# A change to a kernel

A Trainium2 kernel in raw Bass. Each change is traced through the code before it is run; then its result is given, and at the end why.

## The inputs

From the reference program:

~~~python
D_MODEL = 2048
BATCH = 1
SEQ = 256
DEPTH = 2
HEAD_DIM = 64
A_Q_HEADS = D_MODEL // (2 * HEAD_DIM)
A_KV_HEADS = 2
A_WINDOW = 128
B_HEADS = D_MODEL // (2 * HEAD_DIM)
C_HEADS = D_MODEL // HEAD_DIM
C_PAIRS = ((128, 1), (512, 4), (2048, 16))
BLOCK = 128
D_FF = ((8 * D_MODEL // 3 + 255) // 256) * 256
N_EVEN = (DEPTH + 1) // 2
N_ODD = DEPTH // 2
EVEN_IN = (A_Q_HEADS + 2 * A_KV_HEADS + 3 * B_HEADS) * HEAD_DIM
EVEN_OUT = (A_Q_HEADS + B_HEADS) * HEAD_DIM
ODD_IN = 3 * C_HEADS * HEAD_DIM
ODD_OUT = C_HEADS * HEAD_DIM
RMS_EPS = 1e-6
kernel_name = 'hybrid_swa_sink_stickbreak_dilated'
_drawn_inputs = setup_inputs
def setup_inputs(seed: int = 0) -> dict:
    key = jax.random.key(seed)
    ks = jax.random.split(key, 15)
    def normal(k, shape, scale):
        return jax.random.normal(k, shape, jnp.float32) * scale
    out_scale = (2.0 * DEPTH) ** -0.5
    return {
        'x': normal(ks[0], (BATCH, SEQ, D_MODEL), 1.0),
        'attn_norm': 1.0 + normal(ks[1], (DEPTH, D_MODEL), 0.1),
        'ffn_norm': 1.0 + normal(ks[2], (DEPTH, D_MODEL), 0.1),
        'even_w_in': normal(ks[3], (N_EVEN, D_MODEL, EVEN_IN), D_MODEL ** -0.5),
        'even_q_norm': 1.0 + normal(ks[4], (N_EVEN, HEAD_DIM), 0.1),
        'even_k_norm': 1.0 + normal(ks[5], (N_EVEN, HEAD_DIM), 0.1),
        'even_sinks': normal(ks[6], (N_EVEN, A_Q_HEADS), 0.5),
        'even_w_out': normal(ks[7], (N_EVEN, EVEN_OUT, D_MODEL), EVEN_OUT ** -0.5 * out_scale),
        'odd_w_in': normal(ks[8], (N_ODD, D_MODEL, ODD_IN), D_MODEL ** -0.5),
        'odd_q_norm': 1.0 + normal(ks[9], (N_ODD, HEAD_DIM), 0.1),
        'odd_k_norm': 1.0 + normal(ks[10], (N_ODD, HEAD_DIM), 0.1),
        'odd_w_out': normal(ks[11], (N_ODD, ODD_OUT, D_MODEL), ODD_OUT ** -0.5 * out_scale),
        'ffn_w_gate': normal(ks[12], (DEPTH, D_MODEL, D_FF), D_MODEL ** -0.5),
        'ffn_w_up': normal(ks[13], (DEPTH, D_MODEL, D_FF), D_MODEL ** -0.5),
        'ffn_w_down': normal(ks[14], (DEPTH, D_FF, D_MODEL), D_FF ** -0.5 * out_scale),
    }
def setup_inputs(seed=0):
    import zlib
    import numpy as np
    out = dict(_drawn_inputs(seed))
    spreads = {}
    factors = {'even_q_norm': 6.21,
     'even_k_norm': 5.646,
     'even_sinks': 23.683,
     'odd_q_norm': 4.162,
     'odd_k_norm': 4.096}
    for name, (base, spread) in spreads.items():
        noise = np.random.default_rng([zlib.crc32(name.encode()), seed]).standard_normal(out[name].shape)
        drawn = base * np.exp(spread * noise) if base else spread * noise
        out[name] = __import__('jax').numpy.asarray(drawn.astype(out[name].dtype))
    for name, factor in factors.items():
        out[name] = (out[name] * factor).astype(out[name].dtype)
    return out
~~~

## The kernel

This version passes the check below. Parts that the changes do not touch are left out, as marked.

~~~python
from contextlib import ExitStack, contextmanager
import numpy as np
import concourse.bass as bass
from concourse import mybir
F32 = mybir.dt.float32
F32R = mybir.dt.float32r
U16 = mybir.dt.uint16
ALU = mybir.AluOpType
ACT = mybir.ActivationFunctionType
AX_X = mybir.AxisListType.X
P = 128
HD = 64
GROUP = 8
NB = 512
CHUNK = 4 * NB
HALF = CHUNK // 2
RAW = 4
SPLIT = 4
AHEAD = 3
EPS = 1e-6
NEG = -1e30
S384 = 3 * P
BODY = ("seven", "eight", "eight", "seven", "eight", "eight", "eight", "eight")
PARTS = {"seven": ("two", "one", "sums_a", "sums_b"), "eight": ("pair", "pair")}
KINDS = tuple(kind for of in BODY for kind in PARTS[of])
FIRST_K = 4
SEVENS = tuple((FIRST_K + i) % len(BODY) for i, of in enumerate(BODY) if of == "seven")
def ends_of_use(body):
    at, out = 0, []
    for of in body:
# ... lines 31 to 38 left out
class Count:
    def __init__(self):
        self.c, self.per, self.i = 0, 0, None
    def past(self, n):
        return self.i is not None or self.c >= n
    def value(self, more=0, unit=1):
        at = (self.c + more) * unit
        return at if self.i is None else self.i * (self.per * unit) + at
    def slot(self, ring, more=0):
        assert self.per % ring == 0
        return (self.c + more) % ring
    def turn(self, ring, more=0, plus=0, unit=1):
        at = ((self.c + more) // ring + plus) * unit
        return at if self.i is None else self.i * (self.per // ring * unit) + at
class Counts:
    def __init__(self):
        self.half = Count()
        self.chunk = Count()
        self.made = Count()
        self.raw = Count()
# ... lines 59 to 64 stand in the diff
        self.xT = Count()
        self.rms = Count()
        self.norm = Count()
        self.qkT = Count()
        self.turn = Count()
        self.on_pe = Count()
        self.x_turn = Count()
        self.pair = Count()
        self.hT = Count()
        self.kt = Count()
        self.sets = [Count(), Count()]
# ... lines 76 to 82 stand in the diff
        with eng.Fori(0, rounds) as i:
            for v, k in every:
                v.i, v.per = (i, k) if k else (None, 0)
            yield i
            for (v, k), c in zip(every, start):
                assert v.c in (c, c + k), (v.c, c, k)
                v.i, v.c, v.per = None, c + rounds * k, 0
def steps_at(slots, k):
    at, pairs, lag = slots
# ... lines 92 to 115 left out
    for j, (at, merge) in enumerate(CHAINS_A):
# ... lines 117 to 119 left out
    at = 4 * g
# ... lines 121 to 131 left out
def make_constants(n_a, n_c):
# ... lines 133 to 149 left out
    bias = np.stack([np.float32(2.0 ** (-8.0 * (h + 1) / n)) * -np.maximum(dist, 0.0) + mask for h, n, mask in masked])
    bias = bias.reshape(len(masked) // 2, 2, P, S384).transpose(0, 2, 1, 3)
    return np.concatenate([v.astype(np.float32) for v in parts.values()], 1), \
        {n: v.shape[1] for n, v in parts.items()}, bias.astype(np.float32)
def decoder_kernel(nc, widths, x_in, attn_norm, ffn_norm, even_w_in, even_q_norm, even_k_norm, even_sinks,
# ... lines 155 to 157 left out
    FF = w_gate.shape[2]
    MT = SEQ // P
    KT = D // P
    JB = D // NB
    XQ = 3
    FB = FF // NB
# ... lines 164 to 169 left out
    OFF, at = {}, 0
# ... lines 171 to 178 left out
    with ExitStack() as ctx:
        def sb(name, shape, dt, stack=ctx):
            return stack.enter_context(nc.sbuf_tensor(name, shape, dt))
        def sem(name):
            return ctx.enter_context(nc.semaphore(name))
        sb("to_2k", [P, 480], F32)
        raw = sb("raw", [P, RAW, CHUNK], F32)
        w_hi = sb("w_hi", [P, SPLIT, HALF], F32R)
        w_lo = sb("w_lo", [P, SPLIT, HALF], F32R)
        xT_hi = sb("xT_hi", [P, KT, SEQ], F32R)
# ... lines 189 to 195 stand in the diff
            hT = sb("hT", [P, FK, SEQ], F32, s1)
            silu_g = sb("silu_g", [P, MT, NB], F32, s1)
            hid = sb("hid", [P, MT, NB], F32, s1)
            words = sb("words", [P, 2, MT, NB], U16, s1)
# ... lines 200 to 208 stand in the diff
        k_nat = sb("k_nat", [P, MT, NB], F32)
        v_nat = sb("v_nat", [P, MT, NB], F32)
        qT = sb("qT", [P, 4, SEQ], F32)
        kT = sb("kT", [P, 4, SEQ], F32)
# ... lines 213 to 215 left out
        s_buf = sb("s_buf", [P, 2, S384], F32)
        p_buf = sb("p_buf", [P, 2, S384], F32)
        t_buf = sb("t_buf", [P, 2, S384], F32)
        with ExitStack() as s3:
            p_words = sb("p_words", [P, 2, 2, 2, S384], U16, s3)
# ... lines 221 to 229 stand in the diff
        x_wordsT = (n_wordsT[:, :, :, :, :], q_wordsT)
        c = {n: sb(n, [P, w], F32) for n, w in widths.items()}
        ident = c["ident"]
        gains = sb("gains", [P, 2 * 2 * KT], F32)
# ... lines 234 to 248 left out
        work = [work_all[:, i, :] for i in range(4)]
        down_bank = [acc[0:2], acc[2:4], work[0:2], work[2:4]]
        one_g, six, five = acc[0], acc[2], acc[3]
# ... lines 252 to 257 stand in the diff
        first_loaded = sem("first_loaded")
        third_loaded = sem("third_loaded")
        zeros_made = sem("zeros_made")
# ... lines 261 to 266 left out
        lo_ready = sem("lo_ready")
# ... lines 268 to 274 left out
        xT_ready = sem("xT_ready")
# ... lines 276 to 336 left out
        def for_cut(t):
            return t[:, :].unsqueeze(1).unsqueeze(1).broadcast_to([P, 2, 2, P])
        def load_x(eng, j):
            eng.dma_start(x[:, :, j * NB:(j + 1) * NB],
                          x_in[0].rearrange("(m p) n -> p m n", p=P)[:, :, j * NB:(j + 1) * NB]
                          ).then_inc(x_loaded[j], 16)
        def taken_out(eng, n):
# ... lines 344 to 358 stand in the diff
            raw_halves = {"plain": 1, "pair": 1, "one": 2}.get(kind, 0)
# ... lines 360 to 365 stand in the diff
            n = Counts()
            e.n = n
            norm_a = e.norm_a
# ... lines 369 to 378 left out
            def norm_b(t):
                e.norm_b(t)
                n.norm.c += 1
            def qkT(src, dst, gain, gone=0):
# ... lines 383 to 390 left out
            def nat_words(src, plain=False):
# ... lines 392 to 416 left out
            def block(acc_set, src=(xT_hi, xT_lo), extra=None, first=False, added=None, then="plain"):
                x0 = n.xT.c // JB * JB if n.xT.c % JB else n.xT.c - JB
                for k in range(8):
                    half(hi=then if k + AHEAD >= 8 else "plain", lo=then if k + AHEAD - 1 >= 8 else "plain",
                         src=src, kts=(2 * k, 2 * k + 1), acc_set=acc_set, start=k == 0, stop=k == 7,
# ... lines 422 to 430 left out
            def rms(step):
# ... lines 432 to 451 left out
            def out_projection(gain, kind):
                src = (oT_hi, oT_lo)
# ... lines 454 to 488 left out
            def feed_forward(layer):
# ... lines 490 to 515 left out
                        e.hidden_turn()
                    if k == 7:
                        e.hidden(j)
                        n.hT.c += 1
# ... lines 520 to 527 stand in the diff
                    kinds = 2 * len(ks) * ("pair",) + ahead
                    for i in range(2 * len(ks)):
                        kt = 2 * ks[0] + i
                        half(hi=kinds[i + AHEAD], lo=kinds[i + AHEAD - 1], kt=kt, start=kt == 0, held=held and kt == 0,
                             first_sets=kt == 2 and not held, stop=stop and kt == KT - 1, direct_stop=not stop and kt == 2 * SEVENS[-1] - 1)
                        extra(i)
                def seven(f):
                    kinds = PARTS["seven"] + AHEAD * ("pair",)
                    for i in range(len(PARTS["seven"])):
                        last = f == len(SEVENS) - 1
                        if last and i == 2:
                            e.direct_out(1)
# ... lines 540 to 552 stand in the diff
                            e.hidden_turn()
                    def tail(i):
                        if i == 0:
# ... lines 556 to 562 stand in the diff
                    seven(1)
# ... lines 564 to 571 stand in the diff
                def last_chunk(i):
                    if i == 1:
                        e.hidden_words()
                    if i == 2:
# ... lines 576 to 586 left out
                def rows(at, tiles=4, start=False):
# ... lines 588 to 703 left out
        class Steps:
            def __init__(self, begin=nothing, first_tiles=nothing, second_high=nothing, second_turn=nothing, keep_busy=nothing, first_split=nothing, half=nothing, evacuate=nothing,
                         evacuate_kv=nothing, xT=nothing, norm_a=nothing, norm_b=nothing, qkT=nothing,
                         attend=nothing, partial=nothing, residual=nothing, down_residual=nothing,
                         squares=nothing, rms=nothing, gate=nothing, up=nothing, hidden_words=nothing,
                         hidden_turn=nothing, hidden=nothing, stage=nothing, nat_words=nothing,
                         nat_merge=nothing, nat_scale=nothing, key_merge=nothing,
                         x_words=nothing, x_merge=nothing, x_take=nothing,
                         x_forms=nothing, sums=nothing, direct_out=nothing, mix=nothing):
                self.n, self.begin, self.keep_busy, self.first_split = None, begin, keep_busy, first_split
                self.first_tiles, self.second_high, self.second_turn = first_tiles, second_high, second_turn
                self.half, self.evacuate, self.evacuate_kv, self.xT = half, evacuate, evacuate_kv, xT
                self.norm_a, self.norm_b, self.qkT, self.attend = norm_a, norm_b, qkT, attend
                self.partial, self.residual, self.down_residual = partial, residual, down_residual
                self.squares, self.rms = squares, rms
                self.gate, self.up, self.hidden, self.stage = gate, up, hidden, stage
                self.hidden_words, self.hidden_turn = hidden_words, hidden_turn
                self.nat_words, self.nat_merge, self.nat_scale = nat_words, nat_merge, nat_scale
                self.key_merge, self.x_words, self.x_merge, self.x_take = key_merge, x_words, x_merge, x_take
                self.x_forms, self.sums, self.direct_out, self.mix = x_forms, sums, direct_out, mix
        block = ctx.enter_context(nc.Block())
        @block.sync
        def _(sp):
            n = Counts()
            def chunk(src, tiles=None):
                if n.chunk.past(RAW):
                    sp.wait_ge(lo_ready, n.half.value(2 * (1 - RAW)))
                s = n.chunk.slot(RAW)
                dst = raw[:, s, :]
                if tiles:
                    dst = dst.rearrange("p (t n) -> p t n", t=tiles)
# ... lines 735 to 751 stand in the diff
                    chunk(wv[k][:, :, cols], 4)
                    if after and k in after:
                        after[k]()
            turned, turned_nat, turned_x = Count(), Count(), Count()
            def turn_nat():
                turned_nat.c += 1
                sp.wait_ge(n_split, turned_nat.c)
                if turned_nat.c > 1:
                    sp.wait_ge(n_merged, 2 * (turned_nat.c - 1))
                if turned_x.c:
                    sp.wait_ge(x_merged, 2 * turned_x.c)
                sp.dma_start_transpose(n_wordsT[:, :, :, :, :].rearrange("p w m t q -> p (w m t) q"),
                                       n_words.rearrange("p w m n -> p (w m n)")).then_inc(n_turned, 16)
            def turn_x(j):
                turned_x.c += 1
                sp.wait_ge(x_split, turned_x.c)
                if j < 2:
                    sp.wait_ge(n_merged, 2 * turned_nat.c)
                if turned_x.c > 2:
                    sp.wait_ge(x_merged, 2 * (turned_x.c - 2))
# ... lines 772 to 775 left out
            def turn_weights():
                turned.c += 1
                b = (turned.c - 1) % 2
                sp.wait_ge(p_split, turned.c)
                if turned.c > 2:
                    sp.wait_ge(pt_merged, 2 * (turned.c - 2))
# ... lines 782 to 786 left out
            def load_bias(s):
                if s >= 2:
                    sp.wait_ge(max_made, s - 1)
                sp.dma_start(bias[:, s % 2, :, :], bias_in[s]).then_inc(bias_loaded[s % 2], 16)
            def after(turns, chunks):
                return {k: turns[c] for k, c in chunks if c in turns}
            def out_projection(w, turns={}):
                for which in (range(3), [3]):
                    for j in range(JB):
                        first = 3 * j if len(which) == 3 else 12 + j
                        columns(w, slice(j * NB, (j + 1) * NB), which,
                                after(turns, [(k, first + i) for i, k in enumerate(which)]))
            def feed_forward(layer):
                columns(w_gate[layer], slice(0, NB), after={1: lambda: turn_x(0), 2: lambda: turn_x(1), 3: lambda: turn_x(2)})
                columns(w_up[layer], slice(0, NB))
# ... lines 802 to 815 stand in the diff
                for t in (FK - 4, FK - 3):
                    chunk(w_down[layer][t * P:(t + 1) * P, :])
                rest = w_down[layer][(FK - 2) * P:, :].rearrange("(t p) n -> p t n", p=P)
                for b in range(2):
                    chunk(rest[:, :, b * HALF:(b + 1) * HALF], 2)
            load_x(sp, 0)
            sp.dma_start(ident[:, :], consts[:, OFF["ident"]:OFF["ident"] + P]).then_inc(gain_loaded, 16)
            first = even_w_in[0].rearrange("(c t p) n -> c p t n", t=2, p=P)
            def half_load(h, loaded):
                sp.dma_start(raw[:, h // 2, (h % 2) * HALF:(h % 2 + 1) * HALF].rearrange("p (t n) -> p t n", t=2),
                             first[h][:, :, 0:NB]).then_inc(loaded, 16)
# ... lines 827 to 841 left out
            for name in BIG:
                sp.dma_start(c[name][:, :], consts[:, OFF[name]:OFF[name] + widths[name]]).then_inc(big_loaded, 16)
# ... lines 844 to 860 left out
            for j in range(JB):
                for m in range(MT):
                    sp.wait_ge(result_ready, j * MT + m + 1)
                    sp.dma_start(out[0, m * P:(m + 1) * P, j * NB:(j + 1) * NB],
                                 x[:, m, j * NB:(j + 1) * NB]).then_inc(stored, 16)
            sp.wait_ge(stored, 16 * JB * MT)
        @block.gpsimd
        def _(pool):
            def begin():
# ... lines 870 to 877 left out
                pool.dma_start(sinks[:, :], even_sinks[0:1, :].broadcast_to([P, NA])).then_inc(const_loaded, 16)
                pool.wait_ge(const_loaded, 16 * CONSTS)
            def rms():
                pool.wait_ge(msq_ready, e.n.rms.value(1))
                pool.tensor_tensor(rstd[:, :], msq[:, :], c["half"][:, 0:MT], ALU.pow).then_inc(rstd_ready, 1)
            def norm_b(t):
                pool.wait_ge(hsum_ready, e.n.norm.value(1))
                w = GROUP if t is k_dup else MT * GROUP
                pool.tensor_tensor(hrstd[:, 0:w], hsum[:, 0:w], c["half"][:, 0:w], ALU.pow).then_inc(hrstd_ready, 1)
            def nat_words(src, plain):
# ... lines 888 to 892 left out
                else:
                    pool.wait_ge(normed, n.norm.value())
                if n.turn.c:
                    pool.wait_ge(n_turned, 16 * n.turn.c)
                if n.x_turn.c:
                    pool.wait_ge(x_merged, 2 * n.x_turn.c)
                pairs = src[:, :, :].rearrange("p m n -> p (m n)").bitcast(U16).rearrange("p (n w) -> p n w", w=2)
# ... lines 900 to 906 stand in the diff
            def split(kind="plain"):
                n = e.n
                if n.made.i is None and n.made.c >= HALVES:
                    return
                s, r = n.made.slot(SPLIT), n.raw.slot(2 * RAW)
                if n.made.i is None and n.made.c in (0, 2):
                    act.wait_ge(third_loaded if n.made.c else first_loaded, 16)
                elif kind in ("plain", "pair", "two"):
                    act.wait_ge(raw_loaded[r // 2], n.raw.turn(2 * RAW, plus=1, unit=16))
# ... lines 916 to 925 stand in the diff
                for r, g in ((0, attn_norm), (2 * KT, ffn_norm)):
                    act.dma_start(s_buf[r:r + 2 * KT, 0, 0:P],
                                  g.rearrange("l (t p) -> (l t) p", p=P)).then_inc(gain_loaded, 16)
# ... lines 929 to 932 left out
            def evacuate(dst, acc_set, pairs):
                n = e.n
                act.wait_ge(half_used, n.half.value())
                act.wait_ge(rstd_ready, n.rms.value())
                if dst is v_nat:
                    act.wait_ge(o_done, n.pair.value(pairs))
                elif n.turn.c:
                    act.wait_ge(n_split, n.turn.c)
                    if n.x_turn.c:
                        act.wait_ge(x_merged, 2 * n.x_turn.c)
                elif n.qkT.past(1):
                    act.wait_ge(qkT_done, n.qkT.value())
# ... lines 945 to 947 left out
            def nat_merge(dst, w, turn, scored):
                if w == 0:
                    act.wait_ge(n_turned, 16 * turn)
# ... lines 951 to 956 left out
            def x_merge(j, turn):
                n, b = e.n, (turn - 1) % 2
                act.wait_ge(x_turned[b], 16 * ((turn + 1) // 2))
# ... lines 960 to 967 left out
            def x_take(gain, j, turn):
                b = (turn - 1) % 2
                act.wait_ge(x_merged, 2 * turn)
# ... lines 971 to 976 left out
            def nat_scale(by, turn):
                act.wait_ge(n_merged, 2 * turn)
# ... lines 979 to 1006 left out
            def squares(j, ready):
# ... lines 1008 to 1012 left out
                if n.rms.c or j:
                    act.wait_ge(sumsq_ready, n.rms.c * JB + j)
# ... lines 1015 to 1019 left out
            def qkT(src, dst, gain, gone):
                act.wait_ge(qkT_done, e.n.qkT.value(1))
# ... lines 1022 to 1031 left out
            def attend(what, j, gone, kind, kt0, slope, kv, scored=None):
# ... lines 1033 to 1036 left out
                if what == "hi":
# ... lines 1038 to 1040 left out
                    dst = oT_hi[:, bass.ds(kt0 + j, 1), :].rearrange("p a (m q) -> p (a m) q", m=MT)
                    act.activation(dst, out_banks(j), ACT.Copy).then_inc(ohi_ready, 1)
# ... lines 1043 to 1060 left out
                if what == "score":
# ... lines 1062 to 1064 left out
                    for b in range(2):
                        for m, (lo, hi) in enumerate(((0, P), (P, S384))):
                            last = act.activation(p_buf[:, b, lo:hi], s_buf[:, b, lo:hi], ACT.Exp,
                                                  bias=nmax[:, b, m:m + 1], accum_out=den[:, b, m:m + 1])
# ... lines 1069 to 1072 left out
                if (what, kind) == ("qk", "stick"):
# ... lines 1074 to 1080 left out
                    act.activation(s_buf[:, :, :], s_buf[:, :, :], ACT.Ln, bias=1.0).then_inc(log_ready, 1)
            def gate(acc_set, banks):
                n = e.n
                act.wait_ge(half_used, n.half.value())
                act.wait_ge(rstd_ready, n.rms.value())
                if n.sets[1].past(1):
                    act.wait_ge(acc_free[1], n.sets[1].value())
# ... lines 1088 to 1090 left out
            def x_forms(k):
                if k == 4:
                    act.wait_ge(form_made, 3 * e.n.ffn.value())
                    act.activation(form_hi[:, :, :, :], forms, ACT.Copy).then_inc(fhi_ready, 1)
            def direct_out(i):
                n = e.n
                if i == 0:
                    act.wait_ge(words_ready, n.hT.value(1))
                    act.wait_ge(acc_free[1], n.sets[1].value())
# ... lines 1100 to 1107 left out
            def mix(i):
                n = e.n
                if i == 0:
                    act.wait_ge(wordsT_loaded, n.hT.value(unit=16))
                    act.wait_ge(half_used, n.half.value(-1))
                    act.activation(shared[:, 0, :], one_g, ACT.Copy).then_inc(one_out, 1)
                if i in (2, 4):
                    m = i // 2 - 1
                    act.wait_ge(mixed, n.mix.value(unit=MT) + m + 1)
# ... lines 1117 to 1139 left out
        def _(dve):
            def split(kind="plain"):
                n = e.n
                if n.made.i is None and n.made.c >= HALVES:
# ... lines 1144 to 1167 stand in the diff
                if k == 0:
                    dve.wait_ge(xT_ready, n.xT.value())
                    for f, of in enumerate(SEVENS):
                        last = dve.tensor_tensor(xs_sum[:, f, :, :], xT_hi[:, 2 * of:2 * of + 2, :].bitcast(F32),
                                                 xT_lo[:, 2 * of:2 * of + 2, :].bitcast(F32), ALU.add)
# ... lines 1173 to 1178 left out
                if k == 2:
                    dve.wait_ge(form_made, 3 * done - 2)
                    dve.tensor_tensor(forms[:, :, 3, :], forms[:, :, 2, :], xs_sum[:, :, 1, P:SEQ], ALU.add).then_inc(form_made, 1)
                    dve.wait_ge(form_made, 3 * done - 1)
                    dve.tensor_tensor(forms[:, :, 0, :], xs_sum[:, :, 1, 0:P], forms[:, :, 3, :], ALU.subtract).then_inc(form_made, 1)
                if k == 5:
                    dve.wait_ge(fhi_ready, done)
                    dve.tensor_tensor(form_lo[:, :, :, :], forms, form_hi[:, :, :, :].bitcast(F32), ALU.subtract).then_inc(flo_ready, 1)
            def mix(i):
                n = e.n
                made, t = n.mix.value(unit=2), n.mix.value(unit=MT)
                if i == 1:
                    dve.wait_ge(half_used, n.half.value(-i - 1))
                    dve.wait_ge(direct_free, n.direct.value(unit=4))
                    dve.wait_ge(one_out, n.mix.value(1))
                    dve.tensor_tensor(shared[:, 0, :], shared[:, 0, :], six, ALU.subtract).then_inc(mix_made, 1)
                    dve.tensor_tensor(silu_g[:, 0, :], one_g, silu_g[:, 0, :], ALU.add).then_inc(mixed, 1)
                if i == 2:
                    dve.wait_ge(mix_made, made + 1)
                    dve.tensor_tensor(shared[:, 1, :], shared[:, 0, :], five, ALU.add).then_inc(mix_made, 1)
                if i == 3:
                    dve.wait_ge(mix_made, made + 2)
                    dve.tensor_tensor(silu_g[:, 1, :], shared[:, 1, :], silu_g[:, 1, :], ALU.add).then_inc(mixed, 1)
                if i == 5:
                    dve.tensor_tensor(hid[:, :, :], acc_all[:, 1:2, :].broadcast_to([P, MT, NB]), hid[:, :, :],
                                      ALU.add).then_inc(acc_free[1], 1)
                if i == 6:
                    dve.wait_ge(acc_free[1], n.sets[1].value(1))
                    dve.tensor_tensor(hid[:, :, :], hid[:, :, :], shared, ALU.subtract).then_inc(mix_two, 1)
                if i == 7:
                    dve.wait_ge(mix_two, n.mix.value(1))
# ... lines 1210 to 1215 left out
            def begin():
# ... lines 1217 to 1225 left out
            def nat_words(src, plain):
# ... lines 1227 to 1229 left out
                dve.wait_ge(normed, n.norm.value())
                if n.turn.c:
                    dve.wait_ge(n_turned, 16 * n.turn.c)
# ... lines 1233 to 1243 left out
            def key_merge(dst, w, turn, scored):
                if w == 0:
                    dve.wait_ge(n_turned, 16 * turn)
# ... lines 1247 to 1252 left out
            def x_words(j):
# ... lines 1254 to 1256 left out
                if j < 2:
                    dve.wait_ge(n_turned, 16 * n.turn.c)
# ... lines 1259 to 1264 left out
            def x_merge(j, turn):
                n, b = e.n, (turn - 1) % 2
                dve.wait_ge(x_turned[b], 16 * ((turn + 1) // 2))
# ... lines 1268 to 1273 left out
            def x_take(gain, j, turn):
                b = (turn - 1) % 2
                for t in range(4):
                    kt = 4 * j + t
                    if t % 2 == 0:
                        dve.wait_ge(xhi_ready, e.n.xT.value(unit=2) + t // 2 + 1)
# ... lines 1280 to 1284 left out
            def xT_low(gain, j, needs, pair):
                for t in range(0 if e.n.xT.c else 2, 4):
                    kt = 4 * j + t
                    if t % 2 == 0:
                        dve.wait_ge(xhi_ready, e.n.xT.value(unit=2) + t // 2 + 1)
# ... lines 1290 to 1294 left out
            def rms():
                k = e.n.rms.value(1)
                dve.wait_ge(sumsq_ready, k * JB)
                dve.tensor_reduce(msq[:, :], sumsq[:, :, :], AX_X, ALU.add).then_inc(sum_made, 1)
                dve.wait_ge(sum_made, k)
                dve.tensor_scalar(msq[:, :], msq[:, :], 1.0 / D, EPS, ALU.mult, ALU.add).then_inc(msq_ready, 1)
            def norm_a(t):
# ... lines 1302 to 1306 left out
                if e.n.turn.c:
                    dve.wait_ge(n_turned, 16 * e.n.turn.c)
                dve.tensor_tensor(sqv, v, v, ALU.mult).then_inc(sq_made, 1)
                dve.wait_ge(sq_made, k)
                dve.tensor_reduce(hsum[:, 0:w], sqv, AX_X, ALU.add).then_inc(hsum_made, 1)
                dve.wait_ge(hsum_made, k)
                dve.tensor_scalar(hsum[:, 0:w], hsum[:, 0:w], 1.0 / HD, EPS, ALU.mult, ALU.add).then_inc(hsum_ready, 1)
            def norm_b(t):
                v = heads_view(t)
                w = v.shape[1]
                dve.wait_ge(hrstd_ready, e.n.norm.value(1))
                dve.tensor_tensor(v, v, hrstd[:, 0:w].unsqueeze(2).broadcast_to([P, w, HD]),
                                  ALU.mult).then_inc(normed, 1)
            def attend(what, j, gone, kind, kt0, slope, kv, scored=None):
# ... lines 1321 to 1323 left out
                if what == "lo":
                    dve.wait_ge(ohi_ready, pair)
                    at = bass.ds(kt0 + j, 1)
                    halves = "p a (m q) -> p (a m) q"
# ... lines 1328 to 1331 left out
                if (what, kind) == ("mid", "stick"):
                    dve.wait_ge(mid_done, pair - NA // 2)
                    dve.wait_ge(o_done, n.pair.value(j))
                    dve.tensor_tensor(cut(score_banks(j)), cut(score_banks(j)), for_cut(c["b_mask"]),
                                      ALU.add).then_inc(s_ready, 1)
# ... lines 1337 to 1358 left out
                if (what, kind) == ("scale", "soft"):
                    dve.wait_ge(p_made, soft)
                    if kv is not None:
                        dve.tensor_tensor(den[:, :, :], den[:, :, :], sink_e[:, :, :], ALU.add).then_inc(den_made, 1)
# ... lines 1363 to 1410 left out
            def down_residual(j, behind):
                n = e.n
                final = n.x.c >= 3 * JB
                halves = n.x.c // (2 * JB) * 2 + j // 2
# ... lines 1415 to 1427 left out
            def up(acc_set, banks):
# ... lines 1429 to 1459 left out
            e = Steps(begin=begin, first_tiles=first_tiles, second_turn=lambda: xT_low(0, 1, None, None),
                      first_split=first_split, half=lambda lo, **w: split(lo), x_forms=x_forms,
                      sums=make_sums, mix=mix, evacuate_kv=evacuate_kv, xT=xT_low,
                      rms=rms, norm_a=norm_a, norm_b=norm_b, attend=attend, partial=partial,
# ... lines 1464 to 1468 left out
        def _(pe):
# ... lines 1470 to 1473 left out
            def begin():
# ... lines 1475 to 1507 left out
            def eight_half(kt, start, stop, direct_stop, held, first_sets):
# ... lines 1509 to 1513 left out
                for w in (1, 0):
                    wh, wl = (t[:, s, w * NB:(w + 1) * NB] for t in (w_hi, w_lo))
                    for m in range(MT):
                        if held and (w, m) != (0, 0):
                            pe.wait_ge(direct_free, n.direct.value(unit=4) - {(1, 0): 3, (1, 1): 1, (0, 1): 0}[w, m])
                        rows = slice(m * P, (m + 1) * P)
# ... lines 1520 to 1522 left out
            def half(src=None, kts=None, acc_set=None, start=False, stop=False, width=NB, needs=None,
# ... lines 1524 to 1532 left out
                if down is None:
# ... lines 1534 to 1539 left out
                    for a, kt in enumerate(kts):
                        wh, wl = (w[:, s, a * width:(a + 1) * width] for w in (w_hi, w_lo))
                        for m in range(MT):
                            rows = slice(m * P, (m + 1) * P)
                            last = three(acc[2 * acc_set + m][:, 0:width], src[0][:, kt, rows], src[1][:, kt, rows],
                                         wh, wl, start and a == 0, stop and a == len(kts) - 1)
                else:
# ... lines 1547 to 1550 left out
                    for b in range(2):
                        wh, wl = (w[:, s, b * NB:(b + 1) * NB] for w in (w_hi, w_lo))
                        for m in range(MT):
                            rows = slice(m * P, (m + 1) * P)
# ... lines 1555 to 1577 left out
            def qkT(src, dst, gain, gone):
# ... lines 1579 to 1588 left out
            def attend(what, j, gone, kind, kt0, slope, kv, scored=None):
                n = e.n
                pair = n.pair.value(j + 1)
                rows = [slice(b * HD, (b + 1) * HD) for b in range(2)]
# ... lines 1593 to 1662 left out
def kernel(**inputs):
# ... lines 1664 to 1668 left out
    consts, widths, bias = make_constants(inputs['even_sinks'].shape[1], inputs['x'].shape[2] // HD)
# ... lines 1670 to 1678 left out
~~~

## The check

Each version is built for the chip and then run in the instruction-level simulator with its race detector on. The run must end, and the outputs must be finite and agree with the reference within bounds. A version can fail by a data race, a semaphore race, a deadlock, NaN or inf, wrong values, a read of memory that it has not written, or a refusal by the build. The simulator fills memory that was never written with NaN and refuses most reads of bytes that still belong to an earlier tile.

## Change 1, to the kernel above

~~~diff
--- before.py
+++ after.py
@@ -59,6 +59,7 @@
         self.up = Count()
         self.sums = Count()
         self.mix = Count()
+        self.unit = Count()
         self.direct = Count()
         self.ffn = Count()
         self.x = Count()
@@ -76,7 +77,7 @@
     @contextmanager
     def loop(self, eng, rounds, sets=(0, 0), **per):
         known = {"half": self.half, "chunk": self.chunk, "made": self.made, "raw": self.raw, "up": self.up,
-                 "sums": self.sums, "mix": self.mix, "direct": self.direct, "norm": self.norm, "qkT": self.qkT, "pair": self.pair,
+                 "sums": self.sums, "mix": self.mix, "unit": self.unit, "direct": self.direct, "norm": self.norm, "qkT": self.qkT, "pair": self.pair,
                  "hT": self.hT, "kt": self.kt}
         every = [(v, per.get(k, 0)) for k, v in known.items()] + list(zip(self.sets, sets))
         start = [v.c for v, _ in every]
@@ -189,7 +190,7 @@
         xT_lo = sb("xT_lo", [P, KT, SEQ], F32R)
         x = sb("x", [P, MT, D], F32)
         with ExitStack() as s0:
-            sums = sb("sums", [P, 4, NB], F32, s0)
+            near = sb("near", [P, 2, 2, NB], F32, s0)
         with ExitStack() as s1:
             stage_hi = sb("stage_hi", [P, 4, SEQ], F32R, s1)
             stage_lo = sb("stage_lo", [P, 4, SEQ], F32R, s1)
@@ -200,9 +201,10 @@
             wordsT = sb("wordsT", [P, 2, MT, 4, P], U16, s1)
             form_hi = sb("form_hi", [P, len(SEVENS), 4, P], F32R, s1)
             form_lo = sb("form_lo", [P, len(SEVENS), 4, P], F32R, s1)
+            far = sb("far", [P, 2, NB], F32, s1)
         shared = words[:, :, :, :].rearrange("p w m n -> p (w m n)").bitcast(F32).rearrange("p (m n) -> p m n", n=NB)
-        xs_sum = sums[:, 0:2, :].rearrange("p f (t s) -> p f t s", t=2)
-        forms = sums[:, 2:4, :].rearrange("p f (c q) -> p f c q", q=P)
+        xs_sum = near[:, 0, :, :].rearrange("p f (t s) -> p f t s", t=2)
+        forms = near[:, 1, :, :].rearrange("p f (c q) -> p f c q", q=P)
         oT_hi = sb("oT_hi", [P, KT, SEQ], F32R)
         oT_lo = sb("oT_lo", [P, KT, SEQ], F32R)
         q_nat = sb("q_nat", [P, MT, NB], F32)
@@ -221,9 +223,9 @@
         t_hi = sb("t_hi", [P, 2, S384], F32R)
         t_lo = sb("t_lo", [P, 2, S384], F32R)
         p_wordsT = sb("p_wordsT", [P, 2, 2, 2, S384], U16)
-        bias = sb("bias", [P, 2, 2, S384], F32)
         t_two = sb("t_two", [P, 2, S384], F32)
         tri_r = sb("tri_r", [P, P], F32R)
+        bias = sb("bias", [P, 2, 2, S384], F32)
         n_wordsT = sb("n_wordsT", [P, 2, MT, 4, P], U16)
         q_wordsT = q_nat[:, :, :].rearrange("p m n -> p (m n)").bitcast(U16).rearrange(
             "p (w m t q) -> p w m t q", w=2, m=MT, t=4)
@@ -252,6 +254,8 @@
         four = acc[1]
         raw_loaded = [sem(f"raw_loaded{i}") for i in range(RAW)]
         up_loaded = [sem(f"up_loaded{i}") for i in range(4)]
+        near_loaded = [sem(f"near_loaded{i}") for i in range(2)]
+        near_added = [sem(f"near_added{i}") for i in range(2)]
         sums_made = sem("sums_made")
         x_summed, form_made, fhi_ready, flo_ready = sem("x_summed"), sem("form_made"), sem("fhi_ready"), sem("flo_ready")
         direct_free, one_out, mix_made, mix_two, mixed, gated = sem("direct_free"), sem("one_out"), sem("mix_made"), sem("mix_two"), sem("mixed"), sem("gated")
@@ -344,15 +348,16 @@
             for free, taken in zip(acc_free, n.sets):
                 if taken.past(1):
                     eng.wait_ge(free, taken.value())
-        def split_views(kind, s, r):
+        def split_views(kind, s, r, unit):
             chunk = raw[:, r // 2, :]
             if kind == "two":
                 return HALF, chunk[:, HALF:CHUNK]
             if kind == "one":
                 return NB, chunk[:, NB:HALF]
-            if kind in ("sums_a", "sums_b"):
-                at = 0 if kind == "sums_a" else 2
-                return HALF, sums[:, at:at + 2, :].rearrange("p a n -> p (a n)")
+            if kind == "sums_a":
+                return HALF, far[:, :, :].rearrange("p a n -> p (a n)")
+            if kind == "sums_b":
+                return HALF, near[:, unit, :, :].rearrange("p a n -> p (a n)")
             return HALF, chunk[:, (r % 2) * HALF:(r % 2 + 1) * HALF]
         def split_over(n, kind):
             n.made.c += 1
@@ -360,6 +365,8 @@
             n.raw.c += raw_halves
             if kind != "plain":
                 n.up.c += raw_halves
+            if kind == "sums_b":
+                n.unit.c += 1
         TURNS_B = ((19, (31, 32), 35, q_nat, qT, NA // 2), (32, (38, 39), None, k_nat, kT, NA // 2),
                    (41, (53, 54), 55, q_nat, qT, NA // 2 + PAIRS), (49, (56, 57), None, k_nat, kT, NA // 2 + PAIRS))
         def walk(eng, e):
@@ -520,8 +527,8 @@
                 def stage(kt, slot):
                     e.stage(kt, slot)
                     n.kt.c += 1
-                def make_sums(step, f, more):
-                    e.sums(step, f, more)
+                def make_sums(step, j, more):
+                    e.sums(step, j, more, layer)
                     if step == 2:
                         n.sums.c += 1
                 def eights(ks, ahead, extra, stop=False, held=False):
@@ -540,13 +547,13 @@
                         half(hi=kinds[i + AHEAD], lo=kinds[i + AHEAD - 1], part=i, f=f, layer=layer)
                         if last and i in (1, 2):
                             e.direct_out(2 * i - 2)
-                def sums_ahead(i):
+                def sums_ahead(j, i):
                     if i in (4, 5, 6):
-                        make_sums(i - 4, 0, 1 if i == 4 else 0)
+                        make_sums(i - 4, j, 1 if i == 4 else 0)
                 def body(j, more):
                     def middle(i):
                         if i < 3:
-                            make_sums(i, 1, 1 if i == 0 else 0)
+                            make_sums(i, j, 1 if i == 0 else 0)
                         if i == 2:
                             e.hidden_words()
                         if i == 3:
@@ -556,7 +563,7 @@
                             e.hidden(j)
                             n.hT.c += 1
                         if more:
-                            sums_ahead(i)
+                            sums_ahead(j + 1, i)
                         e.mix(i)
                     seven(0)
                     eights((5, 6), PARTS["seven"][:AHEAD], middle)
@@ -564,8 +571,8 @@
                     n.direct.c += 1
                     eights(range(FIRST_K), PARTS["seven"][:AHEAD] if more else AHEAD * ("pair",), tail, held=True)
                     n.sets[1].c += 2
-                eights(range(FIRST_K), PARTS["seven"][:AHEAD], sums_ahead)
-                with n.loop(eng, FB - 3, half=len(KINDS), made=len(KINDS), raw=16, up=16, sums=2, mix=1, direct=1, sets=(0, 2),
+                eights(range(FIRST_K), PARTS["seven"][:AHEAD], lambda i: sums_ahead(0, i))
+                with n.loop(eng, FB - 3, half=len(KINDS), made=len(KINDS), raw=16, up=16, sums=2, unit=2, mix=1, direct=1, sets=(0, 2),
                             hT=1) as j:
                     body(j, True)
                 body(FB - 3, False)
@@ -735,17 +742,26 @@
                 sp.dma_start(dst, src).then_inc(raw_loaded[s], 16)
                 n.chunk.c += 1
                 n.half.c += 2
-            def pair_chunk(layer, k, cols, halves, freed):
+            def pair_chunk(layer, k, of, cols, freed):
                 sp.wait_ge(lo_ready, n.half.value(-freed))
                 s, u = n.chunk.slot(RAW), n.up.slot(RAW)
                 dst = raw[:, s, :].rearrange("p (t w n) -> p w t n", t=2, w=2)
                 rows = slice(2 * k * P, (2 * k + 2) * P)
-                for w, of, loaded in ((1, w_gate, raw_loaded[s]), (0, w_up, up_loaded[u])):
-                    sp.dma_start(dst[:, w, :, :],
-                                 of[layer][rows, cols].rearrange("(t p) n -> p t n", p=P)).then_inc(loaded, 16)
+                sp.dma_start(dst[:, 1, :, :],
+                             w_gate[layer][rows, cols].rearrange("(t p) n -> p t n", p=P)).then_inc(raw_loaded[s], 16)
+                if of == "eight":
+                    sp.dma_start(dst[:, 0, :, :],
+                                 w_up[layer][rows, cols].rearrange("(t p) n -> p t n", p=P)).then_inc(up_loaded[u], 16)
+                else:
+                    a, b = (slice((2 * k + t) * P, (2 * k + t + 1) * P) for t in range(2))
+                    f = SEVENS.index(k)
+                    sp.dma_start(dst[:, 0, 1, :], w_up[layer][b, cols]).then_inc(up_loaded[u], 16)
+                    sp.wait_ge(flo_ready, layer + 1)
+                    sp.dma_start(near[:, f, 0, :], w_gate[layer][a, cols]).then_inc(near_loaded[f], 16)
+                    sp.dma_start(near[:, f, 1, :], w_up[layer][b, cols]).then_inc(near_loaded[f], 16)
                 n.chunk.c += 1
                 n.up.c += 1
-                n.half.c += halves
+                n.half.c += len(PARTS[of])
             def columns(w, cols, which=range(KT // 4), after=None):
                 wv = w.rearrange("(c t p) n -> c p t n", t=4, p=P)
                 for k in which:
@@ -802,14 +818,14 @@
                 ends, whole = ends_of_use(BODY)
                 begins = [at - 2 for at in ends]
                 for k in range(FIRST_K):
-                    pair_chunk(layer, k, slice(NB, 2 * NB), 2, 2 * (RAW - 1))
+                    pair_chunk(layer, k, 'eight', slice(NB, 2 * NB), 2 * (RAW - 1))
                 with n.loop(sp, FB - 2, chunk=8, up=8, half=whole) as j:
                     for i, of in enumerate(BODY):
                         k = (FIRST_K + i) % len(BODY)
                         freed = begins[i] - ends[i - RAW] + (whole if i < RAW else 0)
-                        pair_chunk(layer, k, bass.ds(j * NB + (NB if k >= FIRST_K else 2 * NB), NB), len(PARTS[of]), freed)
+                        pair_chunk(layer, k, of, bass.ds(j * NB + (NB if k >= FIRST_K else 2 * NB), NB), freed)
                 for k in range(FIRST_K, KT // 2):
-                    pair_chunk(layer, k, slice((FB - 1) * NB, FB * NB), 2, 2 * (RAW - 1))
+                    pair_chunk(layer, k, 'eight', slice((FB - 1) * NB, FB * NB), 2 * (RAW - 1))
                 with n.loop(sp, FK // 4 - 1, chunk=4, half=8) as j:
                     for t in range(4):
                         chunk(w_down[layer][bass.ds(j * (4 * P) + t * P, P), :])
@@ -900,7 +916,15 @@
                 for w in range(2):
                     last = pool.tensor_copy(n_words[:, w, :, :].rearrange("p m n -> p (m n)"), pairs[:, :, w])
                 last.then_inc(n_split, 1)
-            e = Steps(begin=begin, rms=rms, norm_b=norm_b, nat_words=nat_words)
+            def add_near(step, j, more, layer):
+                if step == 0:
+                    f, at = e.n.sums.slot(2), 2 * SEVENS[e.n.sums.slot(2)] * P
+                    pool.wait_ge(near_loaded[f], e.n.sums.turn(2, plus=1, unit=32))
+                    pool.nop(nofuse=True)
+                    pool.dma_start(near[:, f, :, :],
+                                   w_up[layer][at:at + P, bass.ds(j * NB + NB, NB)].unsqueeze(1).broadcast_to([P, 2, NB]),
+                                   accum_op=ALU.add).then_inc(near_added[f], 16)
+            e = Steps(begin=begin, rms=rms, norm_b=norm_b, nat_words=nat_words, sums=add_near)
             walk(pool, e)
         @block.scalar
         def _(act):
@@ -916,10 +940,10 @@
                 if kind in ("pair", "two"):
                     act.wait_ge(up_loaded[n.up.slot(2 * RAW) // 2], n.up.turn(2 * RAW, plus=1, unit=16))
                 if kind in ("sums_a", "sums_b"):
-                    act.wait_ge(sums_made, n.sums.value(unit=3))
+                    act.wait_ge(sums_made, n.sums.value(unit=2))
                 if n.made.past(SPLIT):
                     act.wait_ge(half_used, n.made.value(1 - SPLIT))
-                out, src = split_views(kind, s, r)
+                out, src = split_views(kind, s, r, n.unit.slot(2))
                 act.activation(w_hi[:, s, 0:out], src, ACT.Copy).then_inc(hi_ready, 1)
                 split_over(n, kind)
             def begin():
@@ -1144,24 +1168,23 @@
                     return
                 s, r = n.made.slot(SPLIT), n.raw.slot(2 * RAW)
                 dve.wait_ge(hi_ready, n.made.value(1))
-                out, src = split_views(kind, s, r)
+                out, src = split_views(kind, s, r, n.unit.slot(2))
                 dve.tensor_tensor(w_lo[:, s, 0:out], src, w_hi[:, s, 0:out].bitcast(F32), ALU.subtract).then_inc(lo_ready, 1)
                 split_over(n, kind)
-            def make_sums(step, f, more):
+            def make_sums(step, j, more, layer):
                 n = e.n
                 assert (n.raw.c + more) % 2 == 0
+                f = n.sums.slot(2)
                 chunk = raw[:, n.raw.slot(2 * RAW, more) // 2, :].rearrange("p (b n) -> p b n", n=NB)
-                if step == 0:
-                    dve.wait_ge(lo_ready, n.made.value((-7, -3)[f]))
-                    dve.wait_ge(flo_ready, n.ffn.value())
+                if step == 1:
+                    dve.wait_ge(lo_ready, n.made.value(-(7, 3)[f] - 1))
+                    dve.wait_ge(near_added[f], n.sums.turn(2, plus=1, unit=16))
                     dve.wait_ge(raw_loaded[n.raw.slot(2 * RAW, more) // 2], n.raw.turn(2 * RAW, more, plus=1, unit=16))
                     dve.wait_ge(up_loaded[n.up.slot(2 * RAW, more) // 2], n.up.turn(2 * RAW, more, plus=1, unit=16))
-                    dve.tensor_tensor(sums[:, 2:4, :], chunk[:, 1:3, :],
-                                      chunk[:, 0:1, :].broadcast_to([P, 2, NB]), ALU.add).then_inc(sums_made, 1)
-                else:
-                    dve.wait_ge(sums_made, n.sums.value(unit=3) + step)
-                    out, a, b = ((1, sums[:, 2, :], chunk[:, 2, :]), (0, sums[:, 1, :], chunk[:, 3, :]))[step - 1]
-                    dve.tensor_tensor(sums[:, out, :], a, b, ALU.add).then_inc(sums_made, 1)
+                    dve.tensor_tensor(far[:, 1, :], near[:, f, 0, :], chunk[:, 2, :], ALU.add).then_inc(sums_made, 1)
+                if step == 2:
+                    dve.wait_ge(sums_made, n.sums.value(unit=2) + 1)
+                    dve.tensor_tensor(far[:, 0, :], far[:, 1, :], chunk[:, 3, :], ALU.add).then_inc(sums_made, 1)
             def x_forms(k):
                 n = e.n
                 done = n.ffn.value()
~~~

### Trace

1. Hunks in order.
- `Counts`: new `unit`, also entered in `loop`'s `known`.
- `sums [P,4,NB]` in `s0` becomes `near [P,2,2,NB]`, 8192 bytes either way. `far [P,2,NB]` (4096 bytes) is appended to `s1`. `xs_sum` and `forms` become views of `near[:,0]` and `near[:,1]`.
- `bias` moves behind `t_two` and `tri_r`.
- New semaphores `near_loaded[2]`, `near_added[2]`.
- `split_views`: `sums_a` reads `far`, `sums_b` reads `near[:, unit]`; `split_over` counts `unit`.
- Walk: `make_sums` passes `j` and `layer`; the loop gets `unit=2`.
- SP `pair_chunk`: seven-chunks load up row b into raw, and gate a and up b into `near[:, f]`.
- Pool `add_near`: accumulating DMA of up row a into both rows of `near[:, f]`.
- ACT waits `sums_made` in units of 2. DVE makes two sums in `far`.

2. Arithmetic. `"p (t w n) -> p w t n"` makes raw blocks 0..3 = up a, gate a, up b, gate b. The old sums were s2 = gate a + up a, s3 = up b + up a, s1 = s2 + up b, s0 = s1 + gate b. The new `near[f,0]` is gate a plus accumulated up a, and `near[f,1]` is up b plus up a. `far[1] = near[f,0] + chunk[2]`, `far[0] = far[1] + chunk[3]`. The four values and their order inside each operand agree.

3. Block 0 of a seven-chunk is no longer loaded. Is it read? "two" takes `HALF:CHUNK` (blocks 2, 3), "one" takes `NB:HALF` (block 1), and the DVE takes blocks 2 and 3. `dst[:, 0, 1, :]` is block 2. No reader of block 0 remains, and `up_loaded[u]` still gets 16 per chunk.

4. Columns and rows. BODY has sevens at positions 0 and 3, so `SEVENS = (4, 7)`. D_FF = 5632, FB = 11. SP runs 9 rounds with columns `j*NB + NB` for k >= 4. Pool calls: j = 0 before the loop; f = 1 with j inside the body; f = 0 with j + 1 when `more`; last, body(8, False) gives f = 1 with j = 8. Each f gets j = 0..8, nine times, as SP does. Row `at = 2*SEVENS[f]*P` equals SP's `2*k*P`, row block a.

5. Counters. `sums` starts at 0 (18 per layer, so even again in layer 1). The first ahead call has slot 0, turn 0: waits 32 on `near_loaded[0]`. After step 2, c = 1. In the loop: c = 1 gives f = 1, value `i*32 + 32`; c = 2 gives f = 0, value `i*32 + 64`, i.e. the next round. c ends at 3 = 1 + 2, which meets the loop's assertion. Layer 1 starts at turn 9, after nine loads of each. `near_added` runs likewise by 16.

6. `unit`: does the lookahead shift it? AHEAD is 3, and the lookahead entering a seven is (two, one, sums_a); sums_b's split falls inside the seven at i = 0. Each body therefore takes sums_b twice, slots 0 then 1, on ACT and on DVE. `per = 2` satisfies `per % ring == 0`, and engines that never split keep c, which the assertion allows.

7. Does the `sums_made` wait match? Ahead of seven(0), steps 0, 1, 2 come at i = 4, 5, 6 after the half, and the ACT split of sums_a comes at i = 7. By then c is increased and the wait is 2c, exactly the two increments. Ahead of seven(1): steps at i = 0, 1, 2, split at i = 3. Step 2 on DVE waits 2c + 1, so `far[1]` is complete before its read. Good.

8. `more` at step 1 is 0. On DVE after i = 5 of the eight halves, lo has covered all eight pairs, so raw.c already points at the next chunk; after i = 1 of the four halves likewise. The slot and the 16-unit loads are those of the seven-chunk.

9. `far` overwritten while sums_a is still being split? For f = 1 at step 1, DVE made = 8 in the round; the wait is for 4, past sums_a and sums_b (halves 2, 3) of seven(0). For f = 0 at i = 5, made = 20; the wait is for 12, past seven(1)'s halves 10 and 11. `lo_ready` follows `hi_ready`, so ACT's read is covered too. These are increments from earlier DVE instructions, so no cycle.

10. `near[f]` overwritten by SP's next round? `ends_of_use` is left out; the calls `begins = at - 2` are consistent with raw ends 2, 6, 8, 10, 14, 16, 18, 20 and whole = 20. At i = 0 the wait is B - 6; the last use of `near[0]`, sums_b, ended at B - 16. At i = 3 the wait is B; `near[1]` ended at B - 8. Each has margin of eight or more halves, so a small error in that reconstruction would not matter.

11. First trip: `near` still holds `xs_sum` and `forms`. SP waits `flo_ready >= layer + 1`; the DVE increments it with the subtract that reads `forms`, after `fhi_ready` (ACT's read) and the `form_made` chain. This replaces DVE's removed `flo_ready` wait; `far` does not lie on `forms`, so DVE needs none itself.

12. The accumulation. The Trainium skill's DMA page says nothing holds an accumulate's bytes between its read and its write, and that the order comes from the completion semaphore. Pool waits the full 32 from both SP loads, then issues; `near_added` by 16 gates DVE, and ACT follows DVE through `sums_made`. Two loads share one semaphore, but only the full sum is waited for, and the next pair is issued after `lo_ready`, hence after this wait. Accumulation is issued from GpSimd, as the page requires, and the destination names each element once; only the source is broadcast.

13. Deadlock? SP's raw and up loads for a seven need only earlier `lo_ready`. DVE's step 1 at made = 8 needs chunk k = 7, whose gate is count B + 0, already passed. Pool has only this work there. `x_forms` needs the first blocks, whose chunks precede the `flo_ready` wait on SP's queue. The line calling `x_forms` is left out. No cycle on the printed lines.

14. Space and overlay. With FK = 44, `s1` (with `s0` overlaid) was 77824 bytes and becomes 81920. The outer buffers through `p_wordsT` end at 74752 + U, U being lines 213 to 215. `t_two` is then 74752+U to 77824+U, `tri_r` to 78336+U, then `bias`. `load_bias(s)` may run ahead of use, so `bias` must lie past 81920: U >= 3584. In the old order it needed U >= 3072 for the same reason. U cannot be formed from the print. The contents of `t_two` and `tri_r` appear dead by layer 0's feed-forward, which makes the move sensible. `n_wordsT` keeps its address and the outer total is unchanged.

15. Weighing: no fault follows from the printed lines. The riskiest new access is the Pool accumulate into `near[:, f]` between SP's loads and the splits; `pool.wait_ge(near_loaded[f], ...unit=32)` and `dve.wait_ge(near_added[f], ...)` close it. The remaining doubt is the unseen size behind `bias` and `far`. The forecast is a pass.

Verdict before the run: it passes the check (chance of passing: 80 in 100).

### Result

The version passed the check. It also gave the right result on a Trainium2 chip.

## Why change 1 passed

A near version failed with a data race:

~~~text
RaceCondition: Single-core race (core 0)
READ(near) without proper synchronization with prior op WRITE(near) which is DVE instruction #1418, but this READ is only synchronized with DVE instructions through #1416. The current op is SDMA packets on SWDGE queue 0 (qPoolDynamic) engines 0,1,2,3,4,5,6,7,8,9,10,11,12,13,14,15 (#28 on engine 0).
Prior Instruction I-5683 : DVE TensorTensor wait:S[xT_ready]>=16 out=[dt.float32@near_set:[[2048, 128], [1, 512]]] in=[dt.float32@xT_hi_set+2048:[[4096, 128], [1, 512]], dt.float32@xT_lo_set+2048:[[4096, 128], [1, 512]]] op=AluOpType.add 
[cut]
~~~

From that version to this one:

~~~diff
--- before.py
+++ after.py
@@ -743,5 +743,5 @@
                 n.chunk.c += 1
                 n.half.c += 2
-            def pair_chunk(layer, k, cols, halves, freed):
+            def pair_chunk(layer, k, of, cols, freed):
                 sp.wait_ge(lo_ready, n.half.value(-freed))
                 s, u = n.chunk.slot(RAW), n.up.slot(RAW)
@@ -750,5 +750,5 @@
                 sp.dma_start(dst[:, 1, :, :],
                              w_gate[layer][rows, cols].rearrange("(t p) n -> p t n", p=P)).then_inc(raw_loaded[s], 16)
-                if k not in SEVENS:
+                if of == "eight":
                     sp.dma_start(dst[:, 0, :, :],
                                  w_up[layer][rows, cols].rearrange("(t p) n -> p t n", p=P)).then_inc(up_loaded[u], 16)
@@ -762,5 +762,5 @@
                 n.chunk.c += 1
                 n.up.c += 1
-                n.half.c += halves
+                n.half.c += len(PARTS[of])
             def columns(w, cols, which=range(KT // 4), after=None):
                 wv = w.rearrange("(c t p) n -> c p t n", t=4, p=P)
@@ -819,12 +819,12 @@
                 begins = [at - 2 for at in ends]
                 for k in range(FIRST_K):
-                    pair_chunk(layer, k, slice(NB, 2 * NB), 2, 2 * (RAW - 1))
+                    pair_chunk(layer, k, 'eight', slice(NB, 2 * NB), 2 * (RAW - 1))
                 with n.loop(sp, FB - 2, chunk=8, up=8, half=whole) as j:
                     for i, of in enumerate(BODY):
                         k = (FIRST_K + i) % len(BODY)
                         freed = begins[i] - ends[i - RAW] + (whole if i < RAW else 0)
-                        pair_chunk(layer, k, bass.ds(j * NB + (NB if k >= FIRST_K else 2 * NB), NB), len(PARTS[of]), freed)
+                        pair_chunk(layer, k, of, bass.ds(j * NB + (NB if k >= FIRST_K else 2 * NB), NB), freed)
                 for k in range(FIRST_K, KT // 2):
-                    pair_chunk(layer, k, slice((FB - 1) * NB, FB * NB), 2, 2 * (RAW - 1))
+                    pair_chunk(layer, k, 'eight', slice((FB - 1) * NB, FB * NB), 2 * (RAW - 1))
                 with n.loop(sp, FK // 4 - 1, chunk=4, half=8) as j:
                     for t in range(4):
~~~

The order of the Pool accumulate after the forms rests on a count. SP issues the loads into `near` only after `sp.wait_ge(flo_ready, layer + 1)`, and Pool waits `near_loaded[f]` at 32 per turn. That implies `flo_ready` only while every load has its own accumulate. With `if of == "eight":` and the tail passing `'eight'`, each f gets 9 loads a layer: 288 at the end of layer 0, while Pool's first wait in layer 1 is (9 + 1) * 32 = 320. Only the layer-1 loads, behind `flo_ready >= 2`, can meet it.

The near version tested `k not in SEVENS`. Its tail over k = 4 to 7 also took the branch for k = 4 and 7, where only `flo_ready >= 1` was needed, so `near_loaded` stood at 320 before layer 1. The message fits: the write waits `xT_ready >= 16`, the fourth group of four and so layer 1, reads `xT_hi` from element 2048 = 8 * 256 (f = 0), and writes `xs_sum`. The SWDGE read was ordered only through DVE #1416, while that write is #1418. The queue number names the accumulate as the likely reader.

The same tail also left `up` block 0 unloaded for two "pair" chunks; its effect on values is not run. The rule, that a counted wait proves only what its increments follow, comes from the code and message.

The trace in hindsight. Step 5 decided it, with step 11: "after nine loads of each" is the count that makes 320 imply `flo_ready >= 2`. The trace never named the tail loop over k = 4 to 7, whose `'eight'` keeps that nine true; step 4 counted only the 9 loop rounds.

Step 6 is false for DVE: "sums_b's split falls inside the seven at i = 0" holds for ACT, which takes `kinds[i + AHEAD]`; DVE takes `kinds[i + AHEAD - 1]`, so i = 1. The two `unit` slots per body still agree.

Step 10 rests on the left-out `ends_of_use`, step 13 partly on a left-out call, step 14 on the unseen U and a guess about `t_two`. The pass shows no fault from these in the simulator, and the chip run gave the right result.

To carry over. When a DMA into a reused buffer is guarded by a counted semaphore that also stands for an earlier wait, count every call that increments it, including tail loops, against the consumer's waits across layers. One extra load lets the next layer's consumer pass early.
